# A change to a kernel

A Trainium2 kernel in raw Bass. Each change is traced through the code before it is run; then its result is given, and at the end why.

## The inputs

From the reference program:

~~~python
D_MODEL = 1024
BATCH = 1
SEQ = 256
DEPTH = 2
DEC_BATCH = 8
DEC_SEQ = 1
PAST_LEN = 2048
PAGE_SIZE = 128
D_MIX = D_MODEL
W_A = D_MIX // 2
RG_BLOCKS = 8
RG_BW = W_A // RG_BLOCKS
CONV_W = 4
RG_C = 8.0
W_B = D_MIX - W_A
HG_HEADS = 4
HG_DK = W_B // HG_HEADS
HG_DV = W_B // HG_HEADS
HK = HG_HEADS * HG_DK
HG_CHUNK = 64
D_IN = 2 * W_A + 2 * HK + 2 * W_B
D_FF = ((8 * D_MODEL // 3 + 255) // 256) * 256
N_EXPERTS = 8
TOP_K = 2
N_DENSE = (DEPTH + 1) // 2
N_MOE = DEPTH // 2
EPS = 1e-6
kernel_name = "hymba_style_rglru_hgrn2_moe_adaln_decode"
F32 = jnp.float32
_drawn_inputs = setup_inputs
def setup_inputs(seed: int = 0) -> dict:
    key = jax.random.key(seed)
    ks = iter(jax.random.split(key, 40))
    def nrm(shape, scale=1.0):
        return jax.random.normal(next(ks), shape, F32) * scale
    u = jax.random.uniform(next(ks), (DEPTH, W_A), F32, minval=0.9, maxval=0.999)
    s = u ** (1.0 / RG_C)
    rg_lambda = jnp.log(s) - jnp.log1p(-s)
    return {
        "x_prompt": nrm((BATCH, SEQ, D_MODEL)),
        "x_sample": nrm((DEC_BATCH, DEC_SEQ, D_MODEL)),
        "c_prompt": nrm((BATCH, D_MODEL)),
        "c_sample": nrm((DEC_BATCH, D_MODEL)),
        "state_rglru_h": nrm((DEPTH, DEC_BATCH, W_A)),
        "state_rglru_conv": nrm((DEPTH, DEC_BATCH, CONV_W - 1, W_A)),
        "state_hgrn": nrm((DEPTH, DEC_BATCH, HG_HEADS, HG_DK, HG_DV), 0.5),
        "mod_w": nrm((DEPTH, D_MODEL, 6 * D_MODEL), 0.5 * D_MODEL ** -0.5),
        "mod_b": nrm((DEPTH, 6 * D_MODEL), 0.02),
        "norm1_g": 1.0 + nrm((DEPTH, D_MODEL), 0.02),
        "norm2_g": 1.0 + nrm((DEPTH, D_MODEL), 0.02),
        "w_in": nrm((DEPTH, D_MODEL, D_IN), D_MODEL ** -0.5),
        "conv_w": nrm((DEPTH, CONV_W, W_A), CONV_W ** -0.5),
        "conv_b": nrm((DEPTH, W_A), 0.02),
        "rg_wa": nrm((DEPTH, RG_BLOCKS, RG_BW, RG_BW), RG_BW ** -0.5),
        "rg_ba": nrm((DEPTH, W_A), 0.02),
        "rg_wx": nrm((DEPTH, RG_BLOCKS, RG_BW, RG_BW), RG_BW ** -0.5),
        "rg_bx": nrm((DEPTH, W_A), 0.02),
        "rg_lambda": rg_lambda,
        "rg_out_g": 1.0 + nrm((DEPTH, W_A), 0.02),
        "hg_lb_logits": nrm((DEPTH, HK), 0.1),
        "hg_norm_g": 1.0 + nrm((DEPTH, W_B), 0.02),
        "w_out": nrm((DEPTH, D_MIX, D_MODEL), D_MIX ** -0.5),
        "ffn_w1": nrm((N_DENSE, D_MODEL, D_FF), D_MODEL ** -0.5),
        "ffn_w3": nrm((N_DENSE, D_MODEL, D_FF), D_MODEL ** -0.5),
        "ffn_w2": nrm((N_DENSE, D_FF, D_MODEL), D_FF ** -0.5),
        "router_w": nrm((N_MOE, D_MODEL, N_EXPERTS), D_MODEL ** -0.5),
        "moe_w1": nrm((N_MOE, N_EXPERTS, D_MODEL, D_FF), D_MODEL ** -0.5),
        "moe_w3": nrm((N_MOE, N_EXPERTS, D_MODEL, D_FF), D_MODEL ** -0.5),
        "moe_w2": nrm((N_MOE, N_EXPERTS, D_FF, D_MODEL), D_FF ** -0.5),
        "final_g": 1.0 + nrm((D_MODEL,), 0.02),
    }
def setup_inputs(seed=0):
    import zlib
    import numpy as np
    out = dict(_drawn_inputs(seed))
    spreads = {}
    factors = {'norm1_g': 2.754,
     'norm2_g': 4.389,
     'rg_ba': 8.0,
     'rg_bx': 6.847,
     'rg_out_g': 23.43,
     'hg_norm_g': 8.0,
     'final_g': 7.749}
    for name, (base, spread) in spreads.items():
        noise = np.random.default_rng([zlib.crc32(name.encode()), seed]).standard_normal(out[name].shape)
        drawn = base * np.exp(spread * noise) if base else spread * noise
        out[name] = __import__('jax').numpy.asarray(drawn.astype(out[name].dtype))
    for name, factor in factors.items():
        out[name] = (out[name] * factor).astype(out[name].dtype)
    return out
~~~

## The kernel

This version passes the check below. Parts that the changes do not touch are left out, as marked.

~~~python
import concourse.bass as bass
from concourse import mybir
from contextlib import ExitStack
D = 1024
T = 256
NS = 8
N = T + NS
P = 128
KC = D // P
L = 2
WA = 512
AC = WA // P
H = 4
U = 3072 // P
F = 2816
FC = F // P
NE = 8
CW = 4
EPS = 1e-6
COND = 1 + NS
LOT = 128
MAXLOTS = NE + 2 * N // (LOT + 1)
G = F // 256
R = 9
SLAB = 2048
LEVELS = 8
def trunk(nc, a, o):
# ... lines 28 to 30 left out
    ALU = mybir.AluOpType
    ACT = mybir.ActivationFunctionType
    AX = mybir.AxisListType
    ctx = ExitStack()
    with ctx:
        def sb(name, shape, dt=fp32):
            return ctx.enter_context(nc.sbuf_tensor(name, shape, dt))
        def sem(name):
            return ctx.enter_context(nc.semaphore(name))
# ... lines 40 to 48 left out
        AT = sb("AT", [P, 2, H, P])
        ATx = sb("ATx", [P, H, P])
        vtok = sb("vtok", [P, 2, H, P])
        S = sb("S", [P, NS * H, P])
# ... lines 53 to 64 left out
        ident = sb("ident", [P, P])
        ones = sb("ones", [P, P])
        mean = {w: sb(f"mean{w}", [P, P]) for w in (D, WA, P)}
        before = sb("before", [P, P])
        rtr = sb("rtr", [P, KC, NE])
        rs = sb("rs", [P, N])
# ... lines 71 to 79 left out
        eps = sb("eps", [P, 1])
# ... lines 81 to 85 left out
        def split_at(name, n, offset, words):
            return [[nc.alloc_sbuf_tensor_at(f"{name}_{part}{i}", [P, words], f32r,
                                             offset=offset + 4 * words * (2 * i + x))
                     for i in range(n)] for x, part in enumerate(("hi", "lo"))]
# ... lines 90 to 98 left out
        ps = [ctx.enter_context(nc.psum_tensor(f"ps{i}", [P, 512], fp32)) for i in range(8)]
        u = uT[:, :].rearrange("p (c n) -> p c n", n=N)
        XA, GA, QB, FB, IB, GB = (u[:, 4 * i:4 * i + 4, :] for i in range(6))
# ... lines 102 to 111 left out
        def lot(i):
            return ar[:, i * W4:(i + 1) * W4].rearrange("p (h n) -> p h n", n=N)
        xc, rg, ig, ag, mu, gt, g2 = (lot(i) for i in range(7))
        LD = [ar[:, 1024 * i:1024 * (i + 1)] for i in range(2)]
        LW = [ar[:, 2048 + 1024 * i:3072 + 1024 * i] for i in range(2)]
# ... lines 117 to 131 left out
        CWW, CB, BA, BX, LAM, OG, LBL, HG, FG = 128, 160, 168, 176, 184, 192, 200, 208, 216
        CS, CP, SCV, SH = 256, 320, 384, 480
        class Stream:
            def __init__(self):
                self.pos = self.n = 0
                self.loads = [0] * R
                self.user = [None] * R
            def take(self):
                s = self.pos % R
                before_, self.user[s] = self.user[s], self.n
                self.pos += 1
                self.n += 1
                self.loads[s] += 1
                return s, self.loads[s], before_
            def align(self):
                self.pos += -self.pos % R
        IT = 4 * R
        LS = 3 * G
        def mod_rows(n):
            return ps[0 if n < MOD_DONE[0] and n % 2 else 7][0:COND, 0:256]
        def mod_columns(n, count=1):
            o_ = 2 * COND * (n - max(x for x in (0,) + MOD_DONE if x <= n))
            return ps[6][:, o_:o_ + 2 * COND * count].rearrange("p (c b) -> p c b", b=COND)
# ... lines 155 to 176 left out
        s_ms = sem("mean_square_ready")
        s_rs = sem("rsqrt_ready")
# ... lines 179 to 208 left out
        s_keT = sem("keT_ready")
# ... lines 210 to 213 left out
        s_vb = sem("v_broadcast")
        s_vbd = sem("v_broadcast_used")
# ... lines 216 to 279 left out
            def __init__(self, eng, s, base=0):
                self.eng, self.s, self.n, self.base = eng, s, 0, base
            def __call__(self, ins):
                self.n += 1
                ins.then_inc(self.s, 1)
                self.eng.wait_ge(self.s, self.base + self.n)
        def wide(x, n):
            return x.unsqueeze(len(x.shape)).broadcast_to(list(x.shape) + [n])
        def slots(eng, i):
            def at(t):
                s = t % R
                per = len(range(s, LS, R))
                eng.wait_ge(full[s], i * (16 * per) + 16 * (LOADS[s] + t // R + 1))
                return ring[:, s, :]
            return at
# ... lines 295 to 298 left out
            def load(src, base_used=None):
                s, n, prev = st.take()
                if prev is not None:
                    sp.wait_ge(used, prev + 1)
                w = src.shape[1] * src.shape[2]
                dst = ring[:, s, 0:w].rearrange("p (k n) -> p k n", k=src.shape[1])
                sp.dma_start(dst, src).then_inc(full[s], 16)
            def projections(n0, n1):
                for n in range(n0, n1):
                    l, g = divmod(n, MG)
                    load(a["mod_w"][l].rearrange("(k p) n -> p k n", p=P)[:, :, g * 256:(g + 1) * 256])
# ... lines 310 to 378 left out
        def _(pool):
# ... lines 380 to 392 left out
            ch(g.iota(iota[:], pattern=[[1, P]], base=0, channel_multiplier=0,
                      allow_small_or_imprecise_dtypes=True))
            ch(g.iota(ar[:, 0:P].bitcast(i32), pattern=[[1, P]], base=0, channel_multiplier=0))
            ch(g.iota(ar[:, P:2 * P].bitcast(i32), pattern=[[0, P]], base=0, channel_multiplier=1))
# ... lines 397 to 417 left out
        def _(pe):
            st = Stream()
            mm = nc.tensor.matmul
            def slab():
                s, n, _ = st.take()
                pe.wait_ge(full[s], 16 * n)
                return ring[:, s, :]
            pe.wait_ge(s_cst, 1)
            pe.wait_ge(s_crow, 16 * 2)
            nc.tensor.transpose(ps[0][:, 0:64 + KC], prow[0:64 + KC, 2, :], ident[0:64 + KC, 0:64 + KC])\
                .then_inc(s_cT, 1)
            pe.wait_ge(s_cond, 1)
            mods = [0, 0]
            def turn_rows():
                n = mods[1]
                pe.wait_ge(s_mev, n + 1)
                if n in MOD_DONE:
                    pe.wait_ge(s_mod, MOD_DONE.index(n) + 1)
                for c in range(2):
                    last = nc.tensor.transpose(mod_columns(n)[:, c, :], modrow[:, n % 2, c * P:(c + 1) * P],
                                               ident[0:COND, 0:COND])
                last.then_inc(s_mtr, 1)
                mods[1] += 1
            def project(count):
                for _ in range(count):
                    n = mods[0]
                    w = slab()[:, 0:2048].rearrange("p (k n) -> p k n", k=KC)
                    ahead = 2 if n < MOD_DONE[0] else 1
                    if n >= ahead:
                        pe.wait_ge(s_mev, n + 1 - ahead)
                    for k in range(KC):
                        last = mm(mod_rows(n), cond[:, k, :], w[:, k, :], start=(k == 0), stop=(k == KC - 1))
                    last.then_inc(used, 1)
                    mods[0] += 1
                    if mods[1] < n:
                        turn_rows()
            project(2)
            pe.wait_ge(s_row, 16 * PARAM_LOADS)
            for t, (tile, rows) in enumerate(((0, P), (1, 96), (3, P), (4, P))):
                last = nc.tensor.transpose(ps[1][:, t * P:t * P + rows], prow[0:rows, tile, :],
                                           ident[0:rows, 0:rows])
            last.then_inc(s_parT, 1)
            pe.wait_ge(s_xrow, 16 * 2)
            for c in range(KC):
# ... lines 462 to 464 left out
                for t in range(2):
                    nc.tensor.transpose(b[:, t * P:(t + 1) * P], xrow[:, t, c * P:(c + 1) * P], ident[:])
                nc.tensor.transpose(b[:, T:N], xrow[0:NS, 2, c * P:(c + 1) * P], ident[0:NS, 0:NS])\
                    .then_inc(s_xTp, 1)
            project(2)
            def mean_square(n, chunks):
                for c in chunks:
                    pe.wait_ge(s_sq, KC * n + c + 1)
                    last = mm(ps[NORM_BANK[n]][:, 0:N], mean[D][:], squares[n][:, c, :],
                              start=(c == 0), stop=(c == KC - 1))
                if c == KC - 1:
                    last.then_inc(s_ms, 1)
            mean_square(0, range(KC))
            project(MOD_DONE[0] - 4)
            turn_rows()
            def layer(l):
                j = 0
                for grp in ORDER:
                    for half in range(2):
                        slab()
                        w, wl = (x[:, :].rearrange("p (k n) -> p k n", k=KC) for x in (wH[j // 2 % 2], wL[0]))
                        for m in range(2):
# ... lines 487 to 491 left out
                            for k in range(KC):
                                if j == 0 and k % 2 == 0:
                                    pe.wait_ge(s_whL, 4 * l + k // 2 + 1)
                                last = mm(bank, wl[:, k, ms], yhH[:, k, :], start=(k == 0), stop=False)
                            last.then_inc(s_wiu, 1)
                            for k in range(KC):
                                mm(bank, w[:, k, ms], fhL[:, k, :], start=False, stop=False)
                                last = mm(bank, w[:, k, ms], yhH[:, k, :], start=False, stop=(k == KC - 1))
                            if m == 0:
                                last.then_inc(s_up, 1)
                            j += 1
                        last.then_inc(used, 1)
                    if grp == 4:
                        pe.wait_ge(s_xc, l + 1)
                        pe.wait_ge(s_gw, 64 * (l + 1))
                        for c in range(AC):
                            for w in range(2):
                                b = 4 + w
                                if c:
                                    pe.wait_ge(s_tg, 8 * l + 2 * c + w - 1)
                                mm(ps[b][:, 0:N], gw[:, w, c, :], xc[:, c, :], start=True, stop=True)\
                                    .then_inc(s_gp, 1)
                pe.wait_ge(s_u, U * (l + 1))
                for t in range(2):
                    for h in range(H):
                        last = nc.tensor.transpose(ps[t][:, h * P:(h + 1) * P],
                                                   IB[:, h, t * P:(t + 1) * P], ident[:])
                last.then_inc(s_vp, 1)
                project(FILL[l][0])
                pe.wait_ge(s_zs, l + 1)
                for c in range(AC):
                    last = mm(ps[4][:, 0:N], mean[WA][:], g2[:, c, :], start=(c == 0), stop=(c == AC - 1))
                last.then_inc(s_ms, 1)
                pe.wait_ge(s_v, l + 1)
                for v in range(LEVELS + 1):
                    pe.wait_ge(s_lw, (LEVELS + 1) * l + v + 1)
                    if v >= 2:
                        pe.wait_ge(s_lc, (LEVELS + 1) * l + v - 1)
                    lw = LW[v % 2].rearrange("p (h t) -> p h t", h=H)
                    if v == LEVELS:
                        for h in range(H):
                            last = mm(ps[2 * (v % 2)][:, h * P:(h + 1) * P], lw[:, h, 0:P], lw[:, h, P:T],
                                      start=True, stop=True)
                    else:
                        for t in range(2):
                            for h in range(H):
                                kk = lw[:, h, t * P:(t + 1) * P] if v else FB[:, h, t * P:(t + 1) * P]
                                qq = lw[:, h, t * P:(t + 1) * P] if v else QB[:, h, t * P:(t + 1) * P]
                                last = mm(ps[2 * (v % 2) + t][:, h * P:(h + 1) * P], kk, qq,
                                          start=True, stop=True)
                    last.then_inc(s_lp, 1)
                    project(FILL[l][1][v])
                pe.wait_ge(s_ke, l + 1)
                pe.wait_ge(s_rs, 3 * l + 2)
                for t in range(2):
                    for h in range(H):
                        last = nc.tensor.transpose(ps[4 + t][:, h * P:(h + 1) * P], ke[:, h, t * P:(t + 1) * P],
                                                   ident[:])
                last.then_inc(s_kp, 1)
                pe.wait_ge(s_lc, (LEVELS + 1) * (l + 1))
                for h in range(H):
                    b = ps[h // 2]
                    w = h % 2 * T
                    mm(b[:, w:w + P], vtok[:, 0, h, :], AT[:, 0, h, :], start=True, stop=True)
                    mm(b[:, w + P:w + T], vtok[:, 0, h, :], ATx[:, h, :], start=True, stop=False)
                    last = mm(b[:, w + P:w + T], vtok[:, 1, h, :], AT[:, 1, h, :], start=False, stop=True)
                last.then_inc(s_op, 1)
                pe.wait_ge(s_keT, l + 1)
                for h in range(H):
                    for t in range(2):
                        last = mm(ps[5][:, h * P:(h + 1) * P], keT[:, t, h, :], vtok[:, t, h, :],
                                  start=(t == 0), stop=(t == 1))
                last.then_inc(s_sf, 1)
                for b in range(NS):
                    if b >= 2:
                        pe.wait_ge(s_vbd, NS * l + b - 1)
                    for h in range(H):
                        last = mm(ps[2 + b % 2][:, h * P:(h + 1) * P],
                                  IB[:, h, T + b:T + b + 1].broadcast_to([P, P]), ident[:],
                                  start=True, stop=True)
                    last.then_inc(s_vb, 1)
                    project(FILL[l][2][b])
                pe.wait_ge(s_vbd, NS * (l + 1))
                pe.wait_ge(s_keT, l + 1)
                for b in range(NS):
                    for h in range(H):
                        c = h * NS + b
                        last = mm(ps[4][:, c:c + 1], S[:, b * H + h, :], QB[:, h, T + b:T + b + 1],
                                  start=True, stop=True)
                last.then_inc(s_osp, 1)
                project(FILL[l][3])
                pe.wait_ge(s_os, l + 1)
                for h in range(H):
                    last = mm(ps[h][:, 0:N], mean[P][:], yT[:, AC + h, :], start=True, stop=True)
                last.then_inc(s_oms, 1)
                project(FILL[l][4])
                turn_rows()
                assert mods[1] == MOD_DONE[l + 1]
                pe.wait_ge(s_oc, l + 1)
                nc.tensor.transpose(ps[4][0:80, 0:P], outc[:, :], ident[:]).then_inc(s_ocp, 1)
                pe.wait_ge(s_y, l + 1)
                for g in range(4):
                    w = slab()[:, 0:2048].rearrange("p (k n) -> p k n", k=KC)
                    for m in range(2):
                        c = 2 * g + m
                        if c >= 4:
                            pe.wait_ge(s_x1, KC * l + c - 3)
                        for k in range(KC):
                            last = mm(ps[c % 4][:, 0:N], w[:, k, m * P:(m + 1) * P], yT[:, k, :],
                                      start=(k == 0), stop=(k == KC - 1))
                        if m == 0:
                            last.then_inc(s_wp, 1)
                    last.then_inc(used, 1)
                    if g:
                        mean_square(2 * l + 1, (2 * g - 2, 2 * g - 1))
                mean_square(2 * l + 1, range(6, KC))
                if l:
                    pe.wait_ge(s_h, 2 * KC * (l + 1))
            def products(out, x, xl, w, wl, start, stop):
                mm(out, x, w, start=start, stop=False)
                mm(out, x, wl, start=False, stop=False)
                return mm(out, xl, w, start=False, stop=stop)
            def dense():
                for d in range(FS):
                    slab()
                    pe.wait_ge(s_fwL, d + 1)
                    if d < 2 * G:
                        g, x = divmod(d, 2)
                        if x == 0 and g >= 2:
                            pe.wait_ge(s_fa, 2 * g - 2)
                        w, wl = (y[d % 2][:, :].rearrange("p (k n) -> p k n", k=KC) for y in (wH, wL))
                        for m in range(2):
                            ms = slice(m * P, (m + 1) * P)
                            for k in range(KC):
# ... lines 626 to 650 left out
            def route():
                rows = (P, P, NS)
                pe.wait_ge(s_rtr, 16)
                for t in range(3):
                    for k in range(KC):
                        last = mm(ps[1][0:rows[t], t * NE:(t + 1) * NE], hT[:, k, t * P:t * P + rows[t]],
                                  rtr[:, k, :], start=(k == 0), stop=(k == KC - 1))
                last.then_inc(s_lg, 1)
                for t in range(3):
                    for q in range(2):
# ... lines 661 to 663 left out
                        for c in range(4):
                            last = nc.tensor.transpose(ps[2 + n % 2][0:rows[t], c * P:(c + 1) * P],
                                                       hT[:, 4 * q + c, t * P:t * P + rows[t]], ident[:])
                        last.then_inc(s_htp, 1)
                pe.wait_ge(s_msk, 1)
                m = rt[:, 2]
                for t in range(3):
                    o_ = ps[0][0:rows[t], t * NE:(t + 1) * NE]
                    for s in range(t):
                        mm(o_, ones[:, 0:rows[t]], m[:, s, :], start=(s == 0), stop=False)
                    mm(o_, before[0:rows[t], 0:rows[t]], m[0:rows[t], t, :], start=(t == 0), stop=True)
                for t in range(3):
                    last = mm(ps[0][:, 3 * NE:4 * NE], ones[0:rows[t], :], m[0:rows[t], t, :],
                              start=(t == 0), stop=(t == 2))
                last.then_inc(s_rk, 1)
                project(MOD_LAST)
                turn_rows()
            def gather(n, q):
                pe.wait_ge(s_sel, n + 1)
                for c in range(4 * q, 4 * q + 4):
                    for t in range(3):
                        last = mm(ps[7][:, c % 4 * P:c % 4 * P + P],
                                  h2tok[0:ROWS[t], t, c * P:(c + 1) * P], sel[0:ROWS[t], t, :],
                                  start=(t == 0), stop=(t == 2))
                last.then_inc(s_gth, 1)
            def turn_gates():
                for t in range(3):
                    last = nc.tensor.transpose(ps[7][:, t * P:t * P + ROWS[t]], gat[0:ROWS[t], t, :],
                                               ident[0:ROWS[t], 0:ROWS[t]])
                last.then_inc(s_gTp, 1)
            def moe():
# ... lines 695 to 700 left out
                with pe.Fori(0, lots) as i:
                    pe.wait_ge(s_hgL, i * 2 + 2)
                    for t, (kind, g) in enumerate(LOT_ORDER):
# ... lines 704 to 725 left out
                        if t in TURN_AT:
                            g = TURN_AT[t]
                            pe.wait_ge(s_mua, i * G + g + 1)
                            for m in range(2):
                                last = nc.tensor.transpose(ps[6][:, m * P:(m + 1) * P], ac[g % 2][:, m, :],
                                                           ident[:])
                            last.then_inc(s_aT, 1)
                        if t in SCATTER_AT:
                            c = SCATTER_AT[t]
                            pe.wait_ge(s_gT, i + 1)
                            pe.wait_ge(s_scd, i * KC + c + 1)
                            mm(ps[7][:, 0:N], ytok[:, c * P:(c + 1) * P], gatT, start=True, stop=True)\
                                .then_inc(s_sc, 1)
                        if t == GATES_AT:
# ... lines 740 to 749 left out
                for c in range(KC):
                    if c >= 2:
                        pe.wait_ge(s_scd, lots * KC + c)
                    mm(ps[6 + c % 2][:, 0:N], ytok[:, c * P:(c + 1) * P], gatT, start=True, stop=True)\
                        .then_inc(s_sc, 1)
                    if c >= 3:
                        mean_square(2 * L, (c - 3,))
                mean_square(2 * L, range(KC - 3, KC))
            layer(0)
            dense()
            layer(1)
            route()
            st.align()
            assert st.n == SLABS
            moe()
            for n in range(6):
                q, t = divmod(n, 3)
                if n >= 2:
                    pe.wait_ge(s_fr, n - 1)
                for c in range(4 * q, 4 * q + 4):
                    if t == 0:
                        pe.wait_ge(s_fin, c + 1)
                    last = nc.tensor.transpose(ps[2 + n % 2][0:ROWS[t], c % 4 * P:(c % 4 + 1) * P],
                                               hT[:, c, t * P:t * P + ROWS[t]], ident[:])
                last.then_inc(s_ft, 1)
        @block.scalar
        def _(act_):
            A = nc.scalar.activation
            ch = Chain(act_, c_act)
            for r0, src, n in ((0, a["c_sample"], 64), (64, a["c_prompt"], KC)):
                act_.dma_start(prow[r0:r0 + n, 2, :], src.rearrange("b (c p) -> (b c) p", p=P)).then_inc(s_crow, 16)
            act_.wait_ge(s_cT, 1)
            A(par[:, CS:CS + 64 + KC], ps[0][:, 0:64 + KC], ACT.Copy).then_inc(s_craw, 1)
            act_.wait_ge(s_craw, 1)
            A(cond[:, :, 0], par[:, CP:CP + KC], ACT.Tanh, scale=0.5)
            A(cond[:, :, 1:COND], par[:, CS:CS + 64].rearrange("p (b c) -> p c b", c=KC), ACT.Tanh, scale=0.5)\
                .then_inc(s_act0, 1)
            act_.dma_start(rtr[:, :, :], a["router_w"][0].rearrange("(k p) e -> p k e", p=P)).then_inc(s_rtr, 16)
            for l in range(L):
                act_.dma_start(o["new_conv_sample"][l, :, 0:2, :], a["state_rglru_conv"][l, :, 1:3, :])\
                    .then_inc(s_out, 16)
                outs[0] += 1
            act_.wait_ge(s_gwz, 1)
            def gate_weights(l):
                for x, name in enumerate(("rg_wa", "rg_wx")):
                    for half in range(2):
                        src = a[name][l].rearrange("(c two) i j -> two i c j", two=2)[half]
                        act_.dma_start(gw[64 * half:64 * half + 64, x, :, 64 * half:64 * half + 64], src)\
                            .then_inc(s_gw, 16)
            gate_weights(0)
            rowed = [0]
            def mod_row(count):
                for n in range(rowed[0], rowed[0] + count):
                    act_.wait_ge(used, MOD_SLAB[n] + 1)
                    A(modrow[:, n % 2, :], mod_rows(n), ACT.Copy).then_inc(s_mev, 1)
                rowed[0] += count
            mod_row(2)
            act_.wait_ge(s_parT, 1)
            ch(A(par[:, 0:224], ps[1][:, 0:224], ACT.Copy))
            A(par[:, 384:640], ps[1][:, 256:512], ACT.Copy).then_inc(s_par, 1)
            for c in range(KC):
                act_.wait_ge(s_xTp, c + 1)
                A(xT[:, c, :], ps[2 + c % 4][:, 0:N], ACT.Copy).then_inc(s_xT, 1)
            act_.wait_ge(s_dve0, 1)
            A(sm[:, 1, 0:8], sm[:, 0, 0:8], ACT.Exp, scale=-1.0)
            A(sm[:, 3, 0:8], sm[:, 2, 0:8], ACT.Exp).then_inc(s_act0, 1)
            act_.wait_ge(s_xT, KC)
            for c in range(KC):
                A(squares[0][:, c, :], xT[:, c, :], ACT.Square).then_inc(s_sq, 1)
            mod_row(MOD_DONE[0] - 2)
            def rsqrt(out, in_):
                ch(A(out, in_, ACT.Ln, bias=eps[:, 0:1]))
                return A(out, out, ACT.Exp, scale=-0.5)
            def square(n, c):
                A(squares[n][:, c, :], xT[:, c, :], ACT.Square).then_inc(s_sq, 1)
            def layer(l):
                act_.wait_ge(s_ms, 3 * l + 1)
                rsqrt(rs[:, :], ps[NORM_BANK[2 * l]][:, 0:N]).then_inc(s_rs, 1)
                def in_slab(t):
                    n = W_IN[l] + t
                    act_.wait_ge(full[n % R], 16 * (n // R + 1))
                    if t >= 2:
                        act_.wait_ge(used, n - 1)
                    A(wH[t % 2][:, :], ring[:, n % R, :], ACT.Copy).then_inc(s_wiH, 1)
                if l:
                    act_.wait_ge(used, FFN + FS)
                in_slab(0)
                for i in range(4):
                    act_.wait_ge(s_h, 2 * KC * l + 2 * i + 2)
                    c = slice(2 * i, 2 * i + 2)
                    A(yhH[:, c, :], hT[:, c, :], ACT.Copy).then_inc(s_whH, 1)
                in_slab(1)
                j = 0
                for grp in ORDER:
                    for m in range(4):
                        if m % 2 == 0:
                            act_.wait_ge(s_up, (U // 2) * l + j // 2 + 1)
                        else:
                            act_.wait_ge(used, W_IN[l] + j // 2 + 1)
                        dst = xaP[:, m, CW - 1:] if grp == 0 else u[:, 4 * grp + m, :]
                        if grp == 0:
                            ch(A(u[:, m, T:N], ps[j % 4][:, T:N], ACT.Copy))
                            A(dst, ps[j % 4][:, 0:T], ACT.Copy).then_inc(s_u, 1)
                        else:
                            A(dst, ps[j % 4][:, 0:N], ACT.Copy).then_inc(s_u, 1)
                        j += 1
                        if j % 2 == 0 and j // 2 + 1 < 12:
                            in_slab(j // 2 + 1)
                    if grp == 3:
                        act_.wait_ge(s_u, U * l + j)
                        A(FB, FB, ACT.Exp, scale=-1.0).then_inc(s_fe, 1)
                    if grp == 2:
                        act_.wait_ge(s_f, l + 1)
                        A(oT[:, :, 0:T], oT[:, :, 0:T], ACT.Ln)
                        A(bT[:, :, :], bT[:, :, :], ACT.Ln, scale=2.0 ** 66).then_inc(s_lnf, 1)
                        act_.wait_ge(s_u, U * l + j)
                        A(g2, QB, ACT.Tanh, scale=0.5).then_inc(s_tq, 1)
                    if grp == 4:
                        for c in range(AC):
                            for w in range(2):
                                act_.wait_ge(s_gp, 8 * l + 2 * c + w + 1)
                                bias = sm[:, 4 + w, AC * l + c:AC * l + c + 1]
                                A((rg, ig)[w][:, c, :], ps[4 + w][:, 0:N], ACT.Tanh, bias=bias,
                                  scale=0.5).then_inc(s_tg, 1)
                        act_.wait_ge(s_rdy, l + 1)
                        for c in range(AC):
                            A(ag[:, c, :], rg[:, c, :], ACT.Exp, scale=coef[:, l, c:c + 1])
                        for c in range(AC):
                            ins = A(mu[:, c, :], rg[:, c, :], ACT.Tanh, scale=coef[:, l, c:c + 1])
                        ins.then_inc(s_a, 1)
                act_.wait_ge(s_gi, l + 1)
                A(gt, gt, ACT.Tanh, scale=0.7978845608028654).then_inc(s_tge, 1)
                act_.wait_ge(s_u, U * (l + 1))
                A(oT[:, :, :], GB, ACT.Tanh, scale=0.5).then_inc(s_tgb, 1)
                act_.dma_start(S[:, :, :], a["state_hgrn"][l].rearrange("b h d e -> d (b h) e")).then_inc(s_S, 16)
                act_.wait_ge(s_vp, l + 1)
                ch(A(vtok[:, 0, :, :], ps[0][:, :].rearrange("p (h e) -> p h e", h=H), ACT.Copy))
                A(vtok[:, 1, :, :], ps[1][:, :].rearrange("p (h e) -> p h e", h=H), ACT.Copy).then_inc(s_v, 1)
                fill = FILL[l]
                mod_row(1)
                act_.wait_ge(s_m2, l + 1)
                A(mu, mu, ACT.Sqrt).then_inc(s_mu, 1)
                mod_row(fill[0] - 1)
                act_.wait_ge(s_ms, 3 * l + 2)
                rsqrt(rs[:, :], ps[4][:, 0:N]).then_inc(s_rs, 1)
                for v in range(1, LEVELS + 1):
                    act_.wait_ge(s_ld, LEVELS * l + v)
                    A(LD[v % 2], LD[v % 2], ACT.Exp).then_inc(s_le, 1)
                    if v >= 2:
                        mod_row(fill[1][v - 2])
                for h in range(H):
                    ins = A(ke[:, h, :], bT[:, h, :], ACT.Exp, scale=-1.0, bias=bT[:, h, T - 1:T])
                ins.then_inc(s_kx, 1)
                mod_row(sum(fill[1][LEVELS - 1:]))
                act_.wait_ge(s_kp, l + 1)
                ch(A(keT[:, 0], ps[4][:, :].rearrange("p (h e) -> p h e", h=H), ACT.Copy))
                A(keT[:, 1], ps[5][:, :].rearrange("p (h e) -> p h e", h=H), ACT.Copy).then_inc(s_keT, 1)
                act_.wait_ge(s_op, l + 1)
                ch(A(oT[:, 0:2, 0:T], ps[0][:, :].rearrange("p (h t) -> p h t", h=2), ACT.Copy))
# ... lines 909 to 914 left out
                act_.dma_start(o["new_S_prompt"][l, 0].rearrange("h d e -> d h e"),
                               sfin.rearrange("p (h e) -> p h e", h=H)).then_inc(s_st, 16)
                mod_row(sum(fill[2]))
                act_.wait_ge(s_osp, l + 1)
                ch(A(oT[:, :, T:N], ps[4][:, 0:H * NS].rearrange("p (h b) -> p h b", h=H), ACT.Copy))
                A(yT[:, AC:, :], oT[:, :, :], ACT.Square).then_inc(s_os, 1)
                mod_row(fill[3])
                act_.wait_ge(s_vbd, NS * (l + 1))
                act_.dma_start(o["new_S_sample"][l].rearrange("b h d e -> d (b h) e"), S[:, :, :])\
                    .then_inc(s_st, 16)
                act_.wait_ge(s_oms, l + 1)
                for h in range(H):
                    ch(A(LN_OUT(h), ps[h][:, 0:N], ACT.Ln, bias=eps[:, 0:1]))
                A(ar[:, 0:W4], ar[:, 0:W4], ACT.Exp, scale=-0.5).then_inc(s_ors, 1)
                mod_row(fill[4])
                assert rowed[0] == MOD_DONE[l + 1]
                act_.wait_ge(s_ocp, l + 1)
                A(outr[l][:, :], ps[4][0:80, 0:P], ACT.Copy).then_inc(s_or, 1)
# ... lines 933 to 936 left out
                for c in range(KC):
                    act_.wait_ge(s_x1, KC * l + c + 1)
                    square(2 * l + 1, c)
                act_.wait_ge(s_ms, 3 * l + 3)
                rsqrt(rs[:, :], ps[NORM_BANK[2 * l + 1]][:, 0:N]).then_inc(s_rs, 1)
            def vector_stores(l):
                act_.wait_ge(s_or, l + 1)
                for dst, r0, n_ in (
                        (o["new_h_prompt"][l, 0].rearrange("(c p) -> c p", p=P), 0, 4),
                        (o["new_h_sample"][l].rearrange("b (c p) -> (b c) p", p=P), 4, 32),
                        (o["new_conv_prompt"][l, 0].rearrange("j (c p) -> (j c) p", p=P), 36, 12)):
                    act_.dma_start(dst, outr[l][r0:r0 + n_, :]).then_inc(s_out, 16)
                    outs[0] += 1
                for b in range(NS):
                    act_.dma_start(o["new_conv_sample"][l, b, CW - 2].rearrange("(c p) -> c p", p=P),
                                   outr[l][48 + 4 * b:52 + 4 * b, :]).then_inc(s_out, 16)
                    outs[0] += 1
            def LN_OUT(h):
                return ar[:, h * N:(h + 1) * N]
            def ffn_slab(d):
                s_, loads, width = FFN_SLOT[d]
                act_.wait_ge(full[s_], 16 * loads)
                if d >= 2:
                    act_.wait_ge(used, FFN + d - 1)
                A(wH[d % 2][:, 0:width], ring[:, s_, 0:width], ACT.Copy).then_inc(s_fwH, 1)
# ... lines 962 to 996 left out
            act_.wait_ge(s_red, 1)
            A(rt[:, 20, :, 0], rt[:, 19, :, 0], ACT.Exp).then_inc(s_re, 1)
            vector_stores(1)
            mod_row(MOD_LAST)
            cp = nc.scalar.copy
            def gathered(n, q):
                act_.wait_ge(s_gth, n * 2 + q + 1)
                cp(hgH[:, 4 * q:4 * q + 4, :], ps[7][:, :].rearrange("p (c j) -> p c j", c=4)).then_inc(s_hgH, 1)
            def outputs(n):
                act_.wait_ge(used, n * LS + SLABS)
                for m in range(2):
                    cp(ytok[:, m * 512:(m + 1) * 512], ps[4 + m][:, :]).then_inc(s_yt, 1)
# ... lines 1009 to 1036 left out
            for c in range(KC):
                act_.wait_ge(s_x, c + 1)
                square(2 * L, c)
            act_.wait_ge(s_ms, 3 * L + 1)
            rsqrt(rs[:, :], ps[NORM_BANK[2 * L]][:, 0:N]).then_inc(s_rs, 1)
            for n in range(6):
                q, t = divmod(n, 3)
# ... lines 1044 to 1057 left out
        def _(dve):
            V = nc.vector
# ... lines 1060 to 1103 left out
            def mod_batch(i):
                n0, n1 = ((0,) + MOD_DONE)[i:i + 2]
                dve.wait_ge(s_mtr, n1)
                tt(modT[:, :, :, :].rearrange("p l c b -> p (l c) b")[:, 2 * n0:2 * n1, :],
                   mod_columns(n0, n1 - n0), wide(par[:, MODB + 2 * n0:MODB + 2 * n1], COND), ALU.add)\
                    .then_inc(s_mod, 1)
            mod_batch(0)
            dve.wait_ge(s_mod, 1)
            def modulate(l, which, gcol):
                sc = modT[:, l, (3 * which + 1) * KC:(3 * which + 2) * KC, :]
                shf = modT[:, l, 3 * which * KC:(3 * which + 1) * KC, :]
                ch(stt(modA[:, :, :], sc, 1.0, wide(par[:, gcol + KC * l:gcol + KC * (l + 1)], COND),
                       ALU.add, ALU.mult))
                dve.wait_ge(s_rs, 3 * l + (1 if which == 0 else 3))
                hs = hT[:, :, T:N]
                ch(tt(hs, xT[:, :, T:N], rs[:, T:N].unsqueeze(1).broadcast_to([P, KC, NS]), ALU.mult))
# ... lines 1120 to 1130 left out
            def residual(l, part, c, bank):
                gate = modT[:, l, (3 * part + 2) * KC + c, :]
                tmp = sm[:, 11, c % 2 * NS:(c % 2 + 1) * NS]
                tt(tmp, bank[:, T:N], gate[:, 1:COND], ALU.mult).then_inc(c_dve, 1)
                ch.n += 1
                stt(xT[:, c, 0:T], bank[:, 0:T], gate[:, 0:1], xT[:, c, 0:T], ALU.mult, ALU.add)
                dve.wait_ge(c_dve, ch.n)
                return tt(xT[:, c, T:N], xT[:, c, T:N], tmp, ALU.add)
            def layer(l):
# ... lines 1140 to 1220 left out
                for h in range(H):
                    ts(GB[:, h, :], GB[:, h, :], 0.5, par[:, HG + 4 * l + h:HG + 4 * l + h + 1],
                       ALU.mult, ALU.mult)
                dve.wait_ge(s_rs, 3 * l + 2)
                for c in range(AC):
                    ins = stt(yT[:, c, :], gt[:, c, :],
                              par[:, OG + 4 * l + c:OG + 4 * l + c + 1], rs[:, :], ALU.mult, ALU.mult)
                ch(ins)
                def diff(v):
                    h2 = 1 << (v - 1)
                    b4 = bT[:, :, :].rearrange("p h (n two i) -> p (h n) two i", two=2, i=h2)
                    d4 = LD[v % 2].rearrange("p (n two i) -> p n two i", two=2, i=h2)
                    mid = b4[:, :, 0, h2 - 1:h2]
                    n = b4.shape[1]
                    midb = mid.broadcast_to([P, n, h2])
                    ch(tt(d4[:, :, 1, :], b4[:, :, 1, :], midb, ALU.subtract))
                    tt(d4[:, :, 0, :], midb, b4[:, :, 0, :], ALU.subtract).then_inc(s_ld, 1)
                def take(v):
                    dve.wait_ge(s_lp, (LEVELS + 1) * l + v + 1)
                    if l or v:
                        dve.wait_ge(s_lc, (LEVELS + 1) * l + v)
                    if v == LEVELS:
                        V.tensor_copy(ATx[:, :, :], ps[0][:, :].rearrange("p (h t) -> p h t", h=H))\
                            .then_inc(s_lc, 1)
                        return
                    for t in range(2):
                        ins = V.copy_predicated(AT[:, t], mask[:, v, :].unsqueeze(1).broadcast_to([P, H, P]),
                                                ps[2 * (v % 2) + t][:, :].rearrange("p (h t) -> p h t", h=H))
                    ins.then_inc(s_lc, 1)
# ... lines 1250 to 1272 left out
                for b in range(NS):
                    dve.wait_ge(s_vb, NS * l + b + 1)
                    if b:
                        dve.wait_ge(s_vbd, NS * l + b)
                    ch(tt(vbk, ps[2 + b % 2][:, :].rearrange("p (h e) -> p h e", h=H),
                          wide(FB[:, :, T + b], P), ALU.mult))
                    ins = tt(S[:, b * H:(b + 1) * H, :], S[:, b * H:(b + 1) * H, :], vbk, ALU.add)
                    ins.then_inc(s_vbd, 1)
                dve.wait_ge(s_ors, l + 1)
                ch(tt(yT[:, AC:, :], oT[:, :, :], ar[:, 0:W4].rearrange("p (h n) -> p h n", n=N), ALU.mult))
# ... lines 1283 to 1300 left out
            def ffn_slab(d):
                s_, _, width = FFN_SLOT[d]
                dve.wait_ge(s_fwH, d + 1)
                tt(wL[d % 2][:, 0:width], ring[:, s_, 0:width], wH[d % 2][:, 0:width].bitcast(fp32),
                   ALU.subtract).then_inc(s_fwL, 1)
            def ffn_residual(q):
                dve.wait_ge(used, FFN + 2 * G + 3 * q + 3)
                for c in (2 * q, 2 * q + 1):
                    if c >= 2:
                        dve.wait_ge(s_fx, c - 1)
                    residual(0, 1, c, ps[(q + 1) % 2 * 4 + c % 2]).then_inc(s_fx, 1)
# ... lines 1312 to 1374 left out
            ch(stt(T2, OFF, -1.0, io8, ALU.add, ALU.subtract))
            ch(tt(EB, BLK, T2.unsqueeze(1).broadcast_to([P, 3, NE]), ALU.mult))
            ch(tt(EB, EB, io8.unsqueeze(1).broadcast_to([P, 3, NE]), ALU.add))
            ch(stt(GS, EB, float(LOT), POS, ALU.mult, ALU.add))
            for n, oh in enumerate((OH0, OH1)):
                ch(tt(T1, GS, oh, ALU.mult))
                ch(V.reduce_sum(gsl[:, :, n], T1, AX.X))
            def gathered(n, q):
                dve.wait_ge(s_hgH, n * 2 + q + 1)
                tt(hgL[:, 4 * q:4 * q + 4, :], ps[7][:, :].rearrange("p (c j) -> p c j", c=4),
                   hgH[:, 4 * q:4 * q + 4, :].bitcast(fp32), ALU.subtract).then_inc(s_hgL, 1)
            TILES = [(slice(0, ROWS[t]), t) for t in range(3)]
            def choice(step):
# ... lines 1388 to 1397 left out
                if step == 2:
                    ins = ts(gsl[:, :, :], gsl[:, :, :], float(-LOT), None, ALU.add)
                return ins
            ch(choice(0))
            ch(choice(1))
# ... lines 1403 to 1424 left out
                        dve.wait_ge(s_mus, i * G + g + 1)
                        dve.wait_ge(used, i * LS + SLABS + LOT_ORDER.index((1, g)) + 1)
                        if g >= 2:
                            dve.wait_ge(s_aT, i * G + g - 1)
                        tt(ac[g % 2], sg[g % 2], ps[2 + g % 2][:, 0:256].rearrange("p (m j) -> p m j", m=2),
                           ALU.mult).then_inc(s_mua, 1)
                    if t == LS - 1:
                        gathered(i + 1, 0)
                    if t in DOWN_AT:
                        g = DOWN_AT[t]
                        dve.wait_ge(s_aH, i * G + g + 1)
                        tt(aL[g % 2][:, :], ps[6][:, 0:256], aH[g % 2][:, :].bitcast(fp32),
                           ALU.subtract).then_inc(s_aL, 1)
                    if t in ADD_AT:
                        c = ADD_AT[t]
                        dve.wait_ge(s_sc, i * KC + c + 1)
                        tt(acc[:, c, :], acc[:, c, :], ps[7][:, 0:N], ALU.add).then_inc(s_scd, 1)
                    if t == GATES_AT + 3:
                        dve.wait_ge(s_gTp, i + 1)
                        V.tensor_copy(gatT, ps[7][:, 0:N]).then_inc(s_gT, 1)
                    if t in CHOOSE_AT:
                        step = CHOOSE_AT[t]
                        dve.wait_ge(c_lot, i * 2 + step) if step else dve.wait_ge(s_sel, i + 1)
                        choice(step).then_inc(c_lot if step < 2 else s_sel, 1)
                gathered(i + 1, 1)
            for c in range(KC):
                dve.wait_ge(s_sc, lots * KC + c + 1)
                tt(acc[:, c, :], acc[:, c, :], ps[6 + c % 2][:, 0:N], ALU.add).then_inc(s_scd, 1)
                if c >= 2:
                    dve.wait_ge(s_x, c - 1)
                dve.wait_ge(s_scd, lots * KC + c + 2)
                residual(1, 1, c, acc[:, c, :]).then_inc(s_x, 1)
            dve.wait_ge(s_x, KC)
            dve.wait_ge(s_rs, 3 * L + 1)
            for c in range(KC):
                stt(hT[:, c, :], xT[:, c, :], par[:, FG + c:FG + c + 1], rs[:, :], ALU.mult, ALU.mult)\
                    .then_inc(s_fin, 1)
ORDER = (3, 2, 0, 4, 1, 5)
ORDER_SLABS = tuple(2 * g + h for g in ORDER for h in range(2))
DOWN = ((0, 8), (8, 16), (16, 22))
NORM_BANK = (5, 5, 3, 5, 0)
PARAM_LOADS = 11 + 1 + 4
LN64 = 6 * 0.6931471805599453
MG = 24
MOD_DONE = (8, 32, 44, 48)
FILL = ((4, (1,) * 9, (1,) * 8, 2, 1), (3, (1, 1, 1, 1, 1, 1, 1, 0, 0), (0,) * 8, 1, 1))
assert all(a + sum(b) + sum(c) + d + e == MOD_DONE[l + 1] - MOD_DONE[l]
           for l, (a, b, c, d, e) in enumerate(FILL))
W_IN = (MOD_DONE[0], MOD_DONE[1] + 16 + 34)
W_OUT = tuple(W_IN[l] + 12 + MOD_DONE[l + 1] - MOD_DONE[l] for l in range(2))
FFN = W_OUT[0] + 4
FS = 2 * G + 4 * len(DOWN)
assert FFN + FS == W_IN[1]
FFN_SLOT = [((FFN + d) % R, (FFN + d) // R + 1, SLAB if d < 2 * G else
             256 * (DOWN[(d - 2 * G) % 3][1] - DOWN[(d - 2 * G) % 3][0])) for d in range(FS)]
MOD_LAST = MOD_DONE[3] - MOD_DONE[2]
MOD_SLAB = tuple(range(8)) + tuple(W_IN[l] + 12 + i for l in range(2)
                                   for i in range(MOD_DONE[l + 1] - MOD_DONE[l]))\
    + tuple(W_OUT[1] + 4 + i for i in range(MOD_LAST))
SLABS = W_OUT[1] + 4 + MOD_LAST
def _loads():
    n = [0] * R
    for pos in range(SLABS):
        n[pos % R] += 1
    return n
LOADS = _loads()
ROWS = (P, P, NS)
LOT_ORDER = tuple(x for g in range(G) for x in ([(0, g), (1, g)] + ([(2, g - 1)] if g else []))) + ((2, G - 1),)
FORM_AT = {LOT_ORDER.index((0, g + 1)) if g < G - 1 else 3 * G - 1: g for g in range(G)}
TURN_AT = {LOT_ORDER.index((0, g + 1)) if g < G - 1 else 3 * G - 2: g for g in range(G)}
SCATTER_AT = {4 + 2 * c: c for c in range(KC)}
ADD_AT = {t + 3: c for t, c in SCATTER_AT.items()}
CHOOSE_AT = {25 + k: k for k in range(3)}
GATES_AT = 22
DOWN_AT = {LOT_ORDER.index((2, g)): g for g in range(G)}
_INS = ["x_prompt", "x_sample", "c_prompt", "c_sample", "state_rglru_h", "state_rglru_conv", "state_hgrn",
        "mod_w", "mod_b", "norm1_g", "norm2_g", "w_in", "conv_w", "conv_b", "rg_wa", "rg_ba", "rg_wx", "rg_bx",
        "rg_lambda", "rg_out_g", "hg_lb_logits", "hg_norm_g", "w_out", "ffn_w1", "ffn_w3", "ffn_w2",
        "router_w", "moe_w1", "moe_w3", "moe_w2", "final_g"]
_OUTS = [("y_prompt", (1, T, D)), ("y_sample", (NS, 1, D)), ("new_h_prompt", (L, 1, WA)),
         ("new_conv_prompt", (L, 1, CW - 1, WA)), ("new_S_prompt", (L, 1, H, P, P)),
         ("new_h_sample", (L, NS, WA)), ("new_conv_sample", (L, NS, CW - 1, WA)),
         ("new_S_sample", (L, NS, H, P, P))]
def kernel(**inputs):
    import numpy as np
    import concourse.bacc as bacc
    from concourse.bass_utils import run_bass_kernel_spmd as run
    nc = bacc.Bacc("TRN2", target_bir_lowering=False, num_devices=1)
    arrays, ins, outs = {}, {}, {}
    for name in _INS:
        x = np.ascontiguousarray(inputs[name])
        arrays[f"in_{name}"] = x
        ins[name] = nc.dram_tensor(f"in_{name}", x.shape, mybir.dt.from_np(x.dtype), kind="ExternalInput").ap()
    for name, shape in _OUTS:
        outs[name] = nc.dram_tensor(f"out_{name}", shape, mybir.dt.float32, kind="ExternalOutput").ap()
    trunk(nc, ins, outs)
    r = run(nc, [arrays], core_ids=[0])
    return tuple(r.results[0][f"out_{name}"] for name, _ in _OUTS)
~~~

## The check

Each version is built for the chip and then run in the instruction-level simulator with its race detector on. The run must end, and the outputs must be finite and agree with the reference within bounds. A version can fail by a data race, a semaphore race, a deadlock, NaN or inf, wrong values, a read of memory that it has not written, or a refusal by the build. The simulator fills memory that was never written with NaN and refuses most reads of bytes that still belong to an earlier tile.

## Change 1, to the kernel above

~~~diff
--- before.py
+++ after.py
@@ -562,22 +562,22 @@
                         last = mm(ps[5][:, h * P:(h + 1) * P], keT[:, t, h, :], vtok[:, t, h, :],
                                   start=(t == 0), stop=(t == 1))
                 last.then_inc(s_sf, 1)
-                for b in range(NS):
+                pe.wait_ge(s_keT, l + 1)
+                for b in range(NS + 2):
                     if b >= 2:
                         pe.wait_ge(s_vbd, NS * l + b - 1)
-                    for h in range(H):
-                        last = mm(ps[2 + b % 2][:, h * P:(h + 1) * P],
-                                  IB[:, h, T + b:T + b + 1].broadcast_to([P, P]), ident[:],
-                                  start=True, stop=True)
-                    last.then_inc(s_vb, 1)
-                    project(FILL[l][2][b])
-                pe.wait_ge(s_vbd, NS * (l + 1))
-                pe.wait_ge(s_keT, l + 1)
-                for b in range(NS):
-                    for h in range(H):
-                        c = h * NS + b
-                        last = mm(ps[4][:, c:c + 1], S[:, b * H + h, :], QB[:, h, T + b:T + b + 1],
-                                  start=True, stop=True)
+                    if b < NS:
+                        for h in range(H):
+                            last = mm(ps[2 + b % 2][:, h * P:(h + 1) * P],
+                                      IB[:, h, T + b:T + b + 1].broadcast_to([P, P]), ident[:],
+                                      start=True, stop=True)
+                        last.then_inc(s_vb, 1)
+                        project(FILL[l][2][b])
+                    if b >= 2:
+                        for h in range(H):
+                            c = h * NS + b - 2
+                            last = mm(ps[4][:, c:c + 1], S[:, (b - 2) * H + h, :],
+                                      QB[:, h, T + b - 2:T + b - 1], start=True, stop=True)
                 last.then_inc(s_osp, 1)
                 project(FILL[l][3])
                 pe.wait_ge(s_os, l + 1)
@@ -797,6 +797,9 @@
                         act_.dma_start(gw[64 * half:64 * half + 64, x, :, 64 * half:64 * half + 64], src)\
                             .then_inc(s_gw, 16)
             gate_weights(0)
+            def rsqrt(out, in_):
+                ch(A(out, in_, ACT.Ln, bias=eps[:, 0:1]))
+                return A(out, out, ACT.Exp, scale=-0.5)
             rowed = [0]
             def mod_row(count):
                 for n in range(rowed[0], rowed[0] + count):
@@ -816,15 +819,15 @@
             act_.wait_ge(s_xT, KC)
             for c in range(KC):
                 A(squares[0][:, c, :], xT[:, c, :], ACT.Square).then_inc(s_sq, 1)
+            act_.wait_ge(s_ms, 1)
+            rsqrt(rs[:, :], ps[NORM_BANK[0]][:, 0:N]).then_inc(s_rs, 1)
             mod_row(MOD_DONE[0] - 2)
-            def rsqrt(out, in_):
-                ch(A(out, in_, ACT.Ln, bias=eps[:, 0:1]))
-                return A(out, out, ACT.Exp, scale=-0.5)
             def square(n, c):
                 A(squares[n][:, c, :], xT[:, c, :], ACT.Square).then_inc(s_sq, 1)
             def layer(l):
-                act_.wait_ge(s_ms, 3 * l + 1)
-                rsqrt(rs[:, :], ps[NORM_BANK[2 * l]][:, 0:N]).then_inc(s_rs, 1)
+                if l:
+                    act_.wait_ge(s_ms, 3 * l + 1)
+                    rsqrt(rs[:, :], ps[NORM_BANK[2 * l]][:, 0:N]).then_inc(s_rs, 1)
                 def in_slab(t):
                     n = W_IN[l] + t
                     act_.wait_ge(full[n % R], 16 * (n // R + 1))
@@ -1467,7 +1470,7 @@
 LN64 = 6 * 0.6931471805599453
 MG = 24
 MOD_DONE = (8, 32, 44, 48)
-FILL = ((4, (1,) * 9, (1,) * 8, 2, 1), (3, (1, 1, 1, 1, 1, 1, 1, 0, 0), (0,) * 8, 1, 1))
+FILL = ((4, (1,) * 9, (1,) * 8, 2, 1), (3, (1, 0, 1, 0, 1, 0, 1, 0, 0), (0, 0, 1, 0, 0, 1, 0, 0), 2, 1))
 assert all(a + sum(b) + sum(c) + d + e == MOD_DONE[l + 1] - MOD_DONE[l]
            for l, (a, b, c, d, e) in enumerate(FILL))
 W_IN = (MOD_DONE[0], MOD_DONE[1] + 16 + 34)
~~~

### Trace

1. The hunks, in order.
 - PE, layer: the `s_keT` wait moves ahead of a loop now running `range(NS + 2)`. The `ps[4]` matmuls on `S` and `QB` lag two trips behind the broadcasts into `ps[2 + b % 2]`. The wait `s_vbd >= NS*(l+1)` disappears as a separate line. Touched: `ps[2]`, `ps[3]`, `ps[4]`, `S`, `s_vb`, `s_vbd`, `s_osp`, `project`.
 - Scalar: `rsqrt` is defined earlier.
 - Scalar: the first norm's `s_ms >= 1` wait and rsqrt (bank `ps[5]`, `rs`, `s_rs`) move ahead of `mod_row(MOD_DONE[0] - 2)`. `layer(0)` no longer does them.
 - Constant: `FILL[1]` is redistributed, which moves `project` and `mod_row` calls in layer 1.

2. Broadcast loop, semaphore values for l = 0. Trips b=0 and b=1 have no wait; they fill `ps[2]` and `ps[3]`, and `s_vb` reaches 2. Trip b=2 waits `s_vbd >= 1`, refills `ps[2]`, then multiplies `S[:, 0:4]`. Trip b=5 waits 4, refills `ps[3]`, then reads the sample 3 block. Trip b=8 waits 7 and only reads block 6. Trip b=9 waits 8 and reads block 7. The vector engine increments with `ins.then_inc(s_vbd, 1)` on the add that writes block b, so `s_vbd = k+1` covers block k. Every block is waited for at its own value. For l = 1 the offset is 8: trips 2 to 9 wait 9 to 16. The removed wait equals the wait of trip 9.

3. Could the new interleaving hang? Vector trip b needs `s_vb >= b+1`, which PE gives at trip b before it wants `s_vbd >= b+1` at trip b+2. There is no cycle between those two.

4. Columns and bounds. `c = h * NS + b - 2` runs from 0 (h=0, b=2) to 3*8+7 = 31, the same 32 columns of `ps[4]`. The `QB` slice `T + b - 2:T + b - 1` is one column, last index T+7. `(b - 2) * H + h` ends at 31. Each matmul has `start=True, stop=True` on its own column; cleared bits do not alter data already stored, so repeated starts in the bank lose nothing.

5. Does anyone still read bank 4 when the first matmul lands there? Its earlier reader is the `keT[:, 0]` copy, before `s_keT`; that wait now precedes the loop. The next printed reader is after `s_osp`, incremented on trip 9's last matmul. During the loop the vector engine reads `ps[2]`, `ps[3]`, and `project` writes `ps[7]` and `ps[6]`. The scalar lines around `sfin` are partly left out; `s_sf` marks bank 5 as their source. Vector writes to `S` block b and PE reads of block b-2 are disjoint.

6. `last` after trip 9: at b=8 and 9 the broadcast branch is skipped, so `last` is the `ps[4]` matmul. `s_osp` rises once per layer.

7. `FILL[1]`: 3 + (1+0+1+0+1+0+1+0+0 = 4) + (2) + 2 + 1 = 12 = 44 - 32. The assert holds. `MOD_SLAB`, `W_IN` and `W_OUT` depend only on `MOD_DONE`, and no other slab is taken between `W_IN + 12` and `W_OUT`, so the slab order is kept. The scalar side reads the same tuple: 1 + 2 rows, then `fill[1][0..6]` = 4, then `sum(fill[1][7:])` = 0, then 2, 2, 1.

8. Before layer 0, the scalar stream. It does `mod_row(2)` (rows 0 and 1, `s_mev` = 2), then the parameter copies, the eight `xT` copies, two Exp and eight squares. Then comes the new `act_.wait_ge(s_ms, 1)`. Only afterwards does `mod_row(MOD_DONE[0] - 2)` copy rows 2 to 7. Question: does PE reach the increment of `s_ms` with `s_mev` still at 2?

9. PE stream by hand, with `mods = [0, 0]`. The relevant lines are `if n >= ahead: pe.wait_ge(s_mev, n + 1 - ahead)` with `ahead` 2, and, at the end of each projection, `if mods[1] < n: turn_rows()`. Inside `turn_rows` the wait is `pe.wait_ge(s_mev, n + 1)` with n = `mods[1]`.
 - First `project(2)`, n=0: no wait; 0 < 0 is false, so no turn.
 - n=1: no ahead wait; 0 < 1, so row 0 is turned, needing `s_mev >= 1`. Scalar supplies it in `mod_row(2)` once `used` reaches 1. `mods[1]` = 1.
 - Parameter and x transposes follow.
 - Second `project(2)`, n=2: ahead wait is `s_mev >= 1`; then 1 < 2, so row 1 is turned, needing `s_mev >= 2`. This is met. `mods[1]` = 2.
 - n=3: ahead wait is `s_mev >= 2`, met. After the matmuls, 2 < 3, so row 2 is turned, needing `s_mev >= 3`.

10. Who can raise `s_mev` to 3? Only `mod_row` carries `.then_inc(s_mev, 1)`. The third increment is row 2, the first of `mod_row(MOD_DONE[0] - 2)`. That call now stands behind `act_.wait_ge(s_ms, 1)` in the in-order scalar stream. The count 8 - 2 = 6 together with `mod_row(2)` gives all eight rows, so no other early call can exist.

11. Who can raise `s_ms` to 1? `mean_square` increments it at c = 7, and the first call is `mean_square(0, range(KC))`, placed after the second `project(2)`. The other increment, `last.then_inc(s_ms, 1)` in `layer`, is later still in the PE stream. PE is stopped in `turn_rows` at the end of n=3 and reaches neither.

12. So PE waits for `s_mev` 3, held by the scalar engine, while scalar waits for `s_ms` 1, held by PE. In the earlier order, scalar finished the squares and went straight into row 2 with `used` at 3, released PE, and took `s_ms` only in `layer(0)`. The squares are not the blockage: all eight `s_sq` increments precede the new wait. The waits are fixed by program order and do not depend on timing.

13. The remaining part of this hunk: `rsqrt` uses `eps` and `ch`, both available there, and `rs` has no printed earlier user. `NORM_BANK[0]` is 5, away from the modulation banks 0, 6 and 7. The x copies read banks 2 to 5 and finish before the squares. Nothing else appears at fault there.

14. Weighing: the loop restructuring and the `FILL` change hold. The moved rsqrt closes a two-engine cycle before layer 0 on every schedule, ahead of any output. The omitted bodies are not needed for this. The forecast is a hang at startup, with PE in the row 2 turn and scalar at `s_ms`.

Verdict before the run: it deadlocks (chance of passing: 3 in 100).

### Result

The version deadlocked.

~~~text
DeadlockException: Deadlock detected!
simulate(): machine quiescent with 56 timeline(s) still parked — deadlock:
  core 0 I-105: parked on SemWait { wait: SyncWait { sync_type: semaphore, id: 109, ant_name: Some("slab_used"), wait_mode: sem_ge_imm, wait_value: Some(5), wait_reg: None }, receive_overhead_ns: 0 }
  core 0 I-1098: parked on SemWait { wait: SyncWait { sync_type: semaphore, id: 126, ant_name: Some("mod_rows"), wait_mode: sem_ge_imm, wait_value: Some(3), wait_reg: None }, receive_overhead_ns: 29 }
  core 0 I-6479: parked on SemWait { wait: SyncWait { sync_type: semaphore, id: 130, ant_name: Some("mean_square_ready"), wait_mode: sem_ge_imm, wait_value: Some(1), wait_reg: None }, receive_overhead_ns: 8 }
[cut]
~~~

## Trying a fix

Step 12 found this cycle: `mod_rows` at 3 is the PE's row 2 turn, and `mean_square_ready` at 1 is the scalar engine's moved wait. `slab_used` at 5 fits the load stream, starved behind the PE. The message is cut; row 2 must be copied before that wait.

~~~diff
--- before.py
+++ after.py
@@ -820,7 +820,8 @@
             for c in range(KC):
                 A(squares[0][:, c, :], xT[:, c, :], ACT.Square).then_inc(s_sq, 1)
+            mod_row(1)
             act_.wait_ge(s_ms, 1)
             rsqrt(rs[:, :], ps[NORM_BANK[0]][:, 0:N]).then_inc(s_rs, 1)
-            mod_row(MOD_DONE[0] - 2)
+            mod_row(MOD_DONE[0] - 3)
             def square(n, c):
                 A(squares[n][:, c, :], xT[:, c, :], ACT.Square).then_inc(s_sq, 1)
~~~

Row 2 needs `used` at 3, already reached, so `s_mev` becomes 3 and PE runs `mean_square(0, ...)`. Row 3 is first needed at n=4, after `s_ms` rises. The counts 2 + 1 + 5 still give eight rows. The hang hid the reordered `S` loop and the new `FILL[1]`; their printed waits recount cleanly, but left-out lines leave some risk of a race. Chance of passing: 91 in 100.

The patched version passed the check.

The pass confirms that copying row 2 first ends the startup hang, and it exercises the `S` loop and `FILL[1]`, though no run tested those hunks alone; the patched version was not run on a chip. The patch cures the fault. It gives up one part of the early rsqrt: five row copies follow it instead of six. By the printed waits, moving PE's `mean_square(0, range(KC))` ahead of the second `project(2)` is another place to mend; it was not run.

## Why change 1 failed

The deciding rule comes from the code: an increment placed behind a blocked wait in one engine's stream cannot fire. Before the change the scalar engine's first wait on `s_ms` stood in `layer(0)`, behind all eight row copies, so PE's first eight row turns did not depend on it. A chip would hang as well (not run), because the engines synchronise only through semaphores and every other increment of `s_mev` and `s_ms` stands later in the two blocked streams.

The trace in hindsight. The forecast before the failing run was right, and steps 9 to 12 decided it. Step 5 partly rested on left-out scalar lines around `sfin`, which it said. In the failing run PE never reached layer 0, so that run says nothing about the broadcast loop or `FILL[1]`. The patched version keeps both, and its pass in the simulator supports the closures of steps 2 to 7. The same holds for step 13 on `rs` and bank 5. Step 14 is wrong in the words "ahead of any output": the scalar stream issues its two `act_.dma_start(o["new_conv_sample"][l, :, 0:2, :], ...)` stores before the blocked wait. The forecast does not rest on those words.

To carry over. When a wait is moved earlier in one engine's stream, list the increments it now precedes, and trace the engine that must satisfy it up to its own increment, checking whether any wait on the way needs one of those, directly or through another engine.
